# A change to a kernel

A Trainium2 kernel in raw Bass. Each change is traced through the code before it is run; then its result is given, and at the end why.

## The inputs

From the reference program:

~~~python
D_MODEL = 1024
BATCH = 1
SEQ = 256
DEPTH = 1
CHUNK = 64
EPS = 1e-6
ROPE_THETA = 10000.0
A_HEADS = 8
A_DK = 64
A_DV = 64
CONV_K = 4
B_HEADS = 8
B_KV_HEADS = 2
B_HD = 64
IDX_HEADS = 8
IDX_HD = 64
TOPK_MAX = 256
N_GROUPS = 4
EXPERTS_PER_GROUP = 4
N_EXPERTS = N_GROUPS * EXPERTS_PER_GROUP
TOPK_IN_GROUP = 2
D_EXPERT = 256
A_QK_W = A_HEADS * A_DK
A_V_W = A_HEADS * A_DV
B_Q_W = B_HEADS * B_HD
B_KV_W = B_KV_HEADS * B_HD
CONV_W = 2 * A_QK_W + A_V_W
IN_SPLITS = (
    ("a_q", A_QK_W), ("a_k", A_QK_W), ("a_v", A_V_W), ("a_z", A_V_W),
    ("a_beta", A_HEADS), ("a_alpha", A_HEADS),
    ("b_q", B_Q_W), ("b_k", B_KV_W), ("b_v", B_KV_W),
    ("i_q", IDX_HEADS * IDX_HD), ("i_k", IDX_HD), ("i_w", IDX_HEADS),
    ("gate_a", D_MODEL), ("gate_b", D_MODEL),
)
D_IN = sum(n for _, n in IN_SPLITS)
PLE_DIM = 256
HG_HEADS = 4
HG_DK = 128
HG_DV = 128
HG_KW = HG_HEADS * HG_DK
HG_VW = HG_HEADS * HG_DV
HG_CHUNK = 64
FOX_HEADS = 8
FOX_DH = 64
FOX_BLOCK = 128
def setup_inputs(seed=0):
    out = dict(first_inputs(seed))
    for name, value in second_inputs(seed + 1).items():
        if name != "x":
            out[name + "_2"] = value
    return out
def setup_inputs(seed=0):
    import zlib
    import numpy as np
    out = dict(_drawn_inputs(seed))
    spreads = {}
    factors = {'b_gate': 7.952,
     'a_norm_g': 3.815,
     'norm2_g': 2.89,
     'b_router_expert': 4.98,
     'norm_mix_g_2': 5.257,
     'hg_lb_logits_2': 8.0,
     'hg_onorm_g_2': 8.0,
     'fox_q_norm_g_2': 8.0,
     'fox_k_norm_g_2': 8.0,
     'norm_ffn_g_2': 15.409,
     'norm_ple_g_2': 200.0,
     'w_ple_gate_2': 23.808,
     'p_2': 8.0,
     'w_ple_proj_2': 8.0}
    for name, (base, spread) in spreads.items():
        noise = np.random.default_rng([zlib.crc32(name.encode()), seed]).standard_normal(out[name].shape)
        drawn = base * np.exp(spread * noise) if base else spread * noise
        out[name] = jnp.asarray(drawn.astype(out[name].dtype))
    for name, factor in factors.items():
        out[name] = (out[name] * factor).astype(out[name].dtype)
    return out
~~~

## The kernel

This version passes the check below. Parts that the changes do not touch are left out, as marked.

~~~python
from contextlib import ExitStack
import concourse.bass as bass
from concourse import mybir
F32 = mybir.dt.float32
F32R = mybir.dt.float32r
BF16 = mybir.dt.bfloat16
I32 = mybir.dt.int32
ALU = mybir.AluOpType
ACT = mybir.ActivationFunctionType
X = mybir.AxisListType.X
P = 128
S = 256
NT = S // P
DM = 1024
KD = DM // P
EPS = 1e-6
# ... lines 17 to 21 left out
Z_Z, Z_BETA, Z_ALPHA, Z_BQ, Z_BV, Z_IQ, Z_IW, TOK_W = 0, 512, 520, 528, 1168, 1296, 1872, 1880
GATE0 = TOK0 + TOK_W
TOK_BLK = 470
N_TOK_BLK = TOK_W // TOK_BLK
HEADS, HD = 8, 64
# ... lines 27 to 31 left out
HG_HEADS, HG_D = 4, 128
TOK0_2 = 1024
TOK_W2 = 2568
Z2_I, Z2_G, Z2_Q, Z2_K, Z2_V, Z2_F = 0, 512, 1024, 1536, 2048, 2560
# ... lines 36 to 43 left out
R_N1, R_N2, R_NMIX, R_NFFN, R_NPLE, R_BG, R_CONV, R_LB, R_ALL = 0, 8, 16, 24, 32, 40, 56, 104, 112
C_FIN, C_ALOG, C_DT, C_ANORM, C_RB, C_ONORM, C_FB, C_QN, C_KN, C_ALL = (
    0, 1024, 1032, 1040, 1104, 1124, 1252, 1260, 1324, 1388)
def two_block_program(nc, x, positions, norm1_g, w_in, b_gate, conv_w, a_log, dt_bias, a_norm_g,
# ... lines 48 to 54 left out
    with ctx:
        def sb(name, shape, dt=F32):
            return ctx.enter_context(nc.sbuf_tensor(name, shape, dt))
        def sem(name):
            return ctx.enter_context(nc.semaphore(name))
# ... lines 60 to 71 left out
        GATE = [add(rows_by(wi, slice(GATE0 + 256 * c, GATE0 + 256 * c + 256))) for c in range(8)]
        PROJ = [[add(rows_by(w[0], slice(512 * c, 512 * c + 512))) for w in (w_proj_a, w_proj_b)]
                for c in range(2)]
        OUT = [[add(half_rows(w_out[0], k, slice(512 * c, 512 * c + 512))) for k in range(2)]
               for c in range(2)]
# ... lines 77 to 84 left out
        TOK2 = [[add(half_rows(wi2, k, slice(TOK0_2 + 512 * b, TOK0_2 + 512 * (b + 1))))
                 for k in range(2)] for b in range(5)]
        GATE2 = [add(rows_by(wi2, slice(GATE0_2 + 256 * c, GATE0_2 + 256 * c + 256)))
                 for c in range(8)]
        PROJ2 = [[add(rows_by(w[0], slice(512 * c, 512 * c + 512)))
                  for w in (w_branch_a_2, w_branch_b_2)] for c in range(2)]
        OUT2 = [[add(half_rows(w_out_2[0], k, slice(512 * c, 512 * c + 512))) for k in range(2)]
# ... lines 92 to 100 left out
        PLEG = [[add(half_rows(w_ple_gate_2[0], k, slice(512 * c, 512 * c + 512)))
# ... lines 102 to 107 stand in the diff
        x_tok = sb("x_tok", [P, NT, DM])
        h_hi = sb("h_hi", [P, KD, S], F32R)
        h_lo = sb("h_lo", [P, KD, S], F32R)
        o_hi = sb("o_hi", [P, 8, S], F32R)
        o_lo = sb("o_lo", [P, 8, S], F32R)
# ... lines 113 to 115 left out
        ident = sb("ident", [P, P])
        upto = sb("upto", [P, P])
        after = sb("after", [P, P])
# ... lines 119 to 123 left out
        chan = sb("chan", [P, R_ALL])
        rep_row = sb("rep_row", [1, C_ALL])
        rep = sb("rep", [P, C_ALL])
# ... lines 127 to 130 left out
        small = sb("small", [P, 640])
        arena = sb("arena", [P, 18900])
        ps = ctx.enter_context(nc.psum_tensor("ps", [P, 8 * 512], F32))
        def bank(b, n=1):
            return ps[:, 512 * b:512 * (b + n)]
        def view(off, *shape):
            n = 1
            for s in shape:
                n *= s
            v = arena[:, off:off + n]
            if len(shape) == 2:
                v = v.rearrange("p (a b) -> p a b", a=shape[0])
            if len(shape) == 3:
                v = v.rearrange("p (a b c) -> p a b c", a=shape[0], b=shape[1])
            if len(shape) == 4:
                v = v.rearrange("p (a b c d) -> p a b c d", a=shape[0], b=shape[1], c=shape[2])
            return v
        def mid(ap, n):
            return ap.unsqueeze(1).broadcast_to([ap.shape[0], n, ap.shape[1]])
        def last(ap, n):
            return ap.unsqueeze(len(ap.shape)).broadcast_to(list(ap.shape) + [n])
        def split3(ap, a):
            return ap.rearrange("p (a b) -> p a b", a=a)
# ... lines 154 to 157 left out
        z_tok = view(0, NT, TOK_W)
# ... lines 159 to 167 left out
        v_new, o_tok = view(16084, NT, 512), view(4784, NT, 512)
# ... lines 169 to 174 left out
        prob = view(10800, NT, HEADS, S)
        rel = view(10800, NT, HEADS, S)
        prob_t = view(14896, 24, P)
        rt1, rt2 = view(14896, NT, 19, 32), view(16112, NT, 19, 32)
        gate = view(0, 16, S)
        ga, gb = view(4096, 4, S), view(5120, 4, S)
        comb_rep = view(0, N_EXP, S)
        act_s = view(4096, 2, 2, S)
        act_p = view(5120, 2, 2, S)
        comb_t = view(6200, S)
        sel_e = view(6500, N_EXP, P)
        z2 = view(0, NT, TOK_W2)
# ... lines 187 to 201 stand in the diff
        e_g, e_gl = split3(small[:, 96:112], 2), split3(small[:, 112:128], 2)
        nrm = split3(small[:, 128:160], 2)
        mx, nmx, den, rden = (split3(small[:, 160 + 16 * n:176 + 16 * n], 2) for n in range(4))
        top8 = small[:, 224:232]
# ... lines 206 to 220 left out
        w_high, w_ready, w_used = sem("w_high"), sem("w_ready"), sem("w_used")
# ... lines 222 to 251 left out
        (s_gate, s_merge, s_merge_hi, s_merged, s_x_ready,
         s_rl_ps, s_rlm, s_rle, s_comb, s_ct_ps, s_ct, s_cr_ps, s_cr, s_sel, s_silu, s_prod2,
         s_ahi, s_a, ) = (sem(n) for n in (
# ... lines 255 to 259 left out
        (s_hev, s_lbe, s_lbs, s_fg, s_logf, s_hd, s_he, s_hx, s_hsc_ps, s_hsc, s_hio, s_hie,
         s_hkd, s_hkt_ps, s_hkt, s_hs_ps, s_hs, s_ho_ps, s_ho) = (sem(n) for n in (
            "hg_in_sbuf", "lb_shifted", "lb_exps", "forget_ready", "log_forget_ready",
# ... lines 263 to 268 stand in the diff
            "result_ready", "result_stored"))
# ... lines 270 to 294 left out
            def step(ins):
                n_pool[0] += 1
                ins.then_inc(s_pool, 1)
                pool.wait_ge(s_pool, n_pool[0])
# ... lines 299 to 336 left out
        def _(act):
            n_act, split_at = [0], [0]
            def step(ins):
                n_act[0] += 1
                ins.then_inc(s_act, 1)
                act.wait_ge(s_act, n_act[0])
            def ahead(i):
                while split_at[0] <= min(i + SPL - 1, N_CH - 1):
                    j = split_at[0]
                    _, kt, n = chunks[j]
                    act.wait_ge(w_in_sem[j % RAW], 16 * (j // RAW + 1))
                    if j >= SPL:
                        act.wait_ge(w_used, j - SPL + 1)
                    act.activation(w_hi[:, j % SPL, 0:kt * n], raw[:, j % RAW, 0:kt * n],
                                   ACT.Copy).then_inc(w_high, 1)
                    split_at[0] += 1
# ... lines 353 to 423 left out
            def softplus(n):
                act.wait_ge(s_spe, n + 1)
                act.activation(sp2, sp2, ACT.Exp).then_inc(s_spx, 1)
                act.wait_ge(s_spl, n + 1)
                act.activation(sp3, sp3, ACT.Ln).then_inc(s_spm, 1)
# ... lines 429 to 443 left out
            for gr in range(2):
# ... lines 445 to 466 left out
                act.activation(state.rearrange("p a b -> p (a b)"), bank(3)[:, 0:128],
                               ACT.Copy).then_inc(s_st, 1)
                act.wait_ge(s_u1, gr + 1)
                for odd, b in ((0, 1), (1, 6)):
                    dst = v_new[:, 1, 256 * gr:256 * gr + 256].rearrange("p (a b d) -> p a b d", a=2, b=2)
                    act.activation(dst[:, :, odd, :], split3(bank(b)[:, 0:128], 2), ACT.Copy).then_inc(s_v1, 1)
                act.wait_ge(s_o_ps, gr + 1)
                act.activation(o_tok[:, 0, 256 * gr:256 * gr + 256], bank(4)[:, 0:256],
                               ACT.Copy).then_inc(s_o, 1)
                for odd, b in ((0, 5), (1, 7)):
                    dst = o_tok[:, 1, 256 * gr:256 * gr + 256].rearrange("p (a b d) -> p a b d", a=2, b=2)
# ... lines 478 to 487 stand in the diff
                act.wait_ge(s_ro_ps, j + 1)
                n = 2 if j < 5 else 1
                act.activation(ro_t[:, 2 * j:2 * j + n, :], split3(bank(2 + j), 2)[:, 0:n, :],
                               ACT.Copy).then_inc(s_ro, 1)
# ... lines 492 to 495 left out
            def exps(prb, src, scale, base):
                for t in range(NT):
                    act.wait_ge(s_nmx, base + t + 1)
                    for h in range(HEADS):
# ... lines 500 to 531 stand in the diff
                    ahead(PR[c][1])
                    act.wait_ge(s_merge, first + c + 1)
                    act.activation(h_hi[:, 4 * c:4 * c + 4, :], ga, ACT.Copy).then_inc(s_merge_hi, 1)
# ... lines 535 to 538 left out
            def ffn(F, first, routed):
                for e in range(len(F)):
                    ahead(F[e][0])
                    act.wait_ge(w_used, F[e][0] + 1)
                    act.activation(act_s[:, e % 2], split3(bank(4 + 2 * (e % 2)), 2),
                                   ACT.Silu).then_inc(s_silu, 1)
                    ahead(F[e][1])
                    if e == 0 and routed:
                        ahead(F[1][1])
                        act.wait_ge(s_ct_ps, 1)
                        act.activation(comb_t[0:16, :], bank(1)[0:16, 0:S], ACT.Copy).then_inc(s_ct, 1)
                        for b in range(8):
                            act.wait_ge(s_cr_ps, b + 1)
                            act.activation(comb_rep[:, 2 * b:2 * b + 2, :], split3(bank(b % 4), 2),
                                           ACT.Copy).then_inc(s_cr, 1)
                    act.wait_ge(s_prod2, first + e + 1)
# ... lines 555 to 561 stand in the diff
            ahead(EXP[0][1])
# ... lines 563 to 569 left out
            for c in range(4):
                ahead(HGQF[c])
# ... lines 572 to 620 stand in the diff
            act.dma_start(p_tok, p_2[0, 0].rearrange("(t p) d -> p t d", p=P)).then_inc(s_p, 16)
# ... lines 622 to 624 left out
            act.activation(o_hi[:, 0:2, :], split3(bank(4), 2), ACT.Copy).then_inc(s_p_hi, 1)
            for c in range(2):
                ahead(PLEG[c][0])
                ahead(PLEG[c][1])
                act.wait_ge(w_used, PLEG[c][1] + 1)
                act.activation(res[:, :, 512 * c:512 * c + 512], split3(bank(2 * c, 2), 2),
                               ACT.Sigmoid).then_inc(s_plg, 1)
        @block.tensor
        def _(pe):
# ... lines 634 to 637 left out
            def weights_still(i, outs, a_hi, a_lo):
                hi, lo = chunk(i)
                kt = chunks[i][1]
                for c, o in enumerate(outs):
                    cols = slice(P * c, P * c + P)
                    for k in range(kt):
                        pe.matmul(o, hi[:, k, cols], a_hi[:, k, :], start=(k == 0), stop=False)
                        pe.matmul(o, hi[:, k, cols], a_lo[:, k, :], start=False, stop=False)
                        last_mm = pe.matmul(o, lo[:, k, cols], a_hi[:, k, :], start=False,
                                            stop=(k == kt - 1))
                last_mm.then_inc(w_used, 1)
            def weights_move(i, outs, a_hi, a_lo, first, end):
                hi, lo = chunk(i)
                kt, n = chunks[i][1:]
                for (t, c), o in outs.items():
                    tok = slice(P * t, P * t + P)
                    cols = slice(512 * c, min(n, 512 * c + 512))
                    for k in range(kt):
                        pe.matmul(o, a_hi[:, k, tok], hi[:, k, cols], start=(first and k == 0), stop=False)
                        pe.matmul(o, a_hi[:, k, tok], lo[:, k, cols], start=False, stop=False)
                        last_mm = pe.matmul(o, a_lo[:, k, tok], hi[:, k, cols], start=False,
                                            stop=(end and k == kt - 1))
                last_mm.then_inc(w_used, 1)
# ... lines 661 to 686 left out
            def tok_block(T, b, width, base):
                if base + b >= 2:
                    pe.wait_ge(s_tok_ev, base + b - 1)
                outs = {(t, 0): bank(4 + 2 * (b % 2) + t)[:, 0:width] for t in range(NT)}
                weights_move(T[b][0], outs, h_hi, h_lo, True, False)
                weights_move(T[b][1], outs, h_hi[:, 4:8], h_lo[:, 4:8], False, True)
# ... lines 693 to 727 left out
            for gr in range(2):
# ... lines 729 to 807 left out
                for u in range(4):
                    h = 4 * gr + u
                    r = 64 * (h % 2)
                    o = bank(5 if r == 0 else 7)[:, HD * (u // 2):HD * (u // 2) + HD]
                    pe.matmul(o, q_dec_t[r:r + 64, h // 2, :], state[r:r + 64, u // 2, :],
                              start=True, stop=False)
# ... lines 814 to 828 stand in the diff
                    b = 2 * j + c
                    for t in range(NT):
                        if b < 4:
                            src = roped[:, t, 2 * b:2 * b + 2, :].rearrange("p a b -> p (a b)")
                        elif b < 6:
                            src = k_dup[:, t, b - 4].rearrange("p a b -> p (a b)")
                        elif b < 10:
                            src = roped[:, t, 2 * b - 2:2 * b, :].rearrange("p a b -> p (a b)")
                        else:
                            src = ik_dup[:, t].rearrange("p a b -> p (a b)")
# ... lines 839 to 850 left out
            for j in range(6):
# ... lines 852 to 855 left out
                for n, h in enumerate(hs):
                    r = 64 * (h % 2)
                    m = pe.matmul(split3(bank((6 + j) % 8), len(hs))[:, n, :],
# ... lines 859 to 871 stand in the diff
                for b in range(2):
                    for h in range(4 * b, 4 * b + 4):
                        r = 64 * (h % 2)
                        for t in range(NT):
                            o = split3(bank(2 + b), 2)[r:r + 64, (h // 2) % 2, P * t:P * t + P]
                            for s in range(t + 1):
                                m = pe.matmul(o, v(s, h), prb_t[:, h if t == 0 else 8 + 2 * h + s, :],
# ... lines 879 to 897 stand in the diff
                for c in range(2):
                    outs = {(t, 0): bank(2 * c + t) for t in range(NT)}
                    for k in range(2):
                        if k == 1:
                            pe.wait_ge(s_merged, 2 * n + 2)
# ... lines 903 to 910 stand in the diff
                tok = slice(P * t, P * t + P)
                for k in range(KD):
                    o = bank(0)[:, 20 * t:20 * t + 20]
                    pe.matmul(o, h_hi[:, k, tok], rt_hi[:, k, 0:20], start=(k == 0), stop=False)
# ... lines 915 to 931 left out
            def ffn(F, first, early):
                for e in range(len(F) + 1):
# ... lines 934 to 942 left out
                    if e >= 1:
                        pe.wait_ge(s_a, first + e)
                        b = 2 * ((e - 1) % 2)
                        outs = {(t, c): bank(2 * t + c) for t in range(NT) for c in range(2)}
                        weights_move(F[e - 1][2], outs, o_hi[:, b:b + 2], o_lo[:, b:b + 2],
# ... lines 948 to 950 left out
# ... lines 951 to 968 stand in the diff
# ... lines 969 to 971 left out
                for u in range(8):
                    b = bank(2 * (n % 2) + u // 4)[:, P * (u % 4):P * (u % 4) + P]
# ... lines 974 to 1005 stand in the diff
            for j in range(6):
                t = by_keys(j)[0]
                hs = heads_of(j)
                for n, h in enumerate(hs):
# ... lines 1010 to 1013 left out
                    if t == 1:
                        pe.matmul(o[:, 0:P], ones[:, :], f_mask[:, 0, h, :], start=False, stop=False)
                        pe.matmul(o[:, 0:P], upto[:, :], last(glog[:, 1, h], P),
                                  start=False, stop=False)
                    own = o[:, P * t:P * t + P]
# ... lines 1019 to 1030 stand in the diff
            pe.wait_ge(s_p, 16)
# ... lines 1032 to 1036 left out
            for c in range(2):
                outs = {(t, 0): bank(2 * c + t) for t in range(NT)}
# ... lines 1039 to 1044 left out
        def _(dve):
            n_dve, split_at = [0], [0]
            mult, add_, sub = ALU.mult, ALU.add, ALU.subtract
            def step(ins):
                n_dve[0] += 1
                ins.then_inc(s_dve, 1)
                dve.wait_ge(s_dve, n_dve[0])
            def mark(ins):
                n_dve[0] += 1
                ins.then_inc(s_dve, 1)
                return n_dve[0]
            def ahead(i):
                while split_at[0] <= min(i + SPL - 1, N_CH - 1):
                    j = split_at[0]
                    _, kt, n = chunks[j]
                    dve.wait_ge(w_high, j + 1)
                    dve.tensor_tensor(w_lo[:, j % SPL, 0:kt * n], raw[:, j % RAW, 0:kt * n],
                                      w_hi[:, j % SPL, 0:kt * n].bitcast(F32), sub).then_inc(w_ready, 1)
                    split_at[0] += 1
# ... lines 1064 to 1132 left out
            def softplus(n, ln_count):
                dve.scalar_tensor_tensor(sp2, sp1, -1.0, sp1, mult, ALU.min).then_inc(s_spe, 1)
                dve.wait_ge(s_spx, n + 1)
                dve.tensor_scalar(sp3, sp2, 1.0, None, add_).then_inc(s_spl, 1)
                dve.wait_ge(s_spm, ln_count)
                step(dve.scalar_tensor_tensor(sp1, sp1, 0.0, sp3, ALU.max, add_))
# ... lines 1139 to 1156 left out
            def h64(ap):
                return ap.rearrange("p (h d) -> p h d", d=HD)
# ... lines 1159 to 1167 left out
            for gr in range(2):
# ... lines 1169 to 1190 left out
                for n in range(1, len(LEVELS)):
                    for t in range(NT):
# ... lines 1193 to 1197 left out
                            dve.tensor_tensor(inv[:, t], inv[:, t], split3(bank(4 + t), 4), sub)
# ... lines 1199 to 1211 stand in the diff
                    ot = o[:, t].rearrange("p (h d) -> p h d", d=dim)
                    m = mark(dve.tensor_tensor(ot, ot, last(nrm[:, t, 0:heads], dim), mult))
                dve.wait_ge(s_dve, m)
# ... lines 1215 to 1226 stand in the diff
            parts = ((qk_in, 0, 10), (ix_in, 10, 19))
            def turn_by(dst, half, trig):
                for src, a, b in parts:
# ... lines 1230 to 1284 left out
            def softmax(prb, srcs, scale, base):
# ... lines 1286 to 1291 left out
                for t in range(NT):
                    k = P * (t + 1)
                    dve.wait_ge(s_exp, 8 * (base + t + 1))
                    step(dve.reciprocal(rden[:, t, 0:8], den[:, t, 0:8]))
                    dve.tensor_tensor(prb[:, t, :, 0:k], prb[:, t, :, 0:k], last(rden[:, t, 0:8], k),
                                      mult).then_inc(s_prob, 1)
            softmax(prob, lambda t: [(slice(0, 8), prob[:, t, :, 0:P * (t + 1)],
                                      lambda: dve.wait_ge(s_msk, 2 if t == 0 else 6))], HD ** -0.5, 0)
            def attention_low(n):
                for b in range(2):
                    dve.wait_ge(s_pv_hi, 2 * n + b + 1)
# ... lines 1303 to 1311 stand in the diff
                    dve.wait_ge(w_used, PR[c][1] + 1)
# ... lines 1313 to 1320 stand in the diff
                                      sub).then_inc(s_merged, 1)
                for c in range(2):
                    ahead(OU[c][0])
                    ahead(OU[c][1])
                    dve.wait_ge(w_used, OU[c][1] + 1)
                    cols = slice(512 * c, 512 * c + 512)
                    m = mark(dve.tensor_tensor(x_tok[:, :, cols], x_tok[:, :, cols], split3(bank(2 * c, 2), 2), add_))
                dve.wait_ge(s_dve, m)
                dve.nop().then_inc(s_x_ready, 1)
            def ffn(F, first, weighted):
                for e in range(len(F)):
# ... lines 1332 to 1346 left out
                    dve.wait_ge(s_ahi, first + e + 1)
                    b = 2 * (e % 2)
                    dve.tensor_tensor(o_lo[:, b:b + 2, :], act_p[:, e % 2], o_hi[:, b:b + 2, :].bitcast(F32),
                                      sub).then_inc(s_a, 1)
                ahead(F[-1][2])
# ... lines 1352 to 1358 stand in the diff
                m = mark(dve.memset(tie[:, j:j + 1], float(4 - j)))
            dve.wait_ge(s_dve, m)
            def one_hot(dst, src, top):
                step(dve.tensor_reduce(top, src, X, ALU.max))
# ... lines 1363 to 1392 left out
            l0, l1 = chan[:, R_LB:R_LB + 4], chan[:, R_LB + 4:R_LB + 8]
            step(dve.tensor_tensor(lbt, l0, l1, ALU.max))
            dve.tensor_tensor(lb, l0, lbt, sub)
# ... lines 1396 to 1404 stand in the diff
            step(dve.tensor_tensor(lb, lb, lbt, mult))
            step(dve.tensor_tensor(lbc, lbc, lbt, mult))
            dve.wait_ge(s_hev, 4)
# ... lines 1408 to 1413 left out
            step(dve.tensor_scalar(hk, hk, -1.0, 1.0, mult, add_))
            dve.nop().then_inc(s_fg, 1)
# ... lines 1416 to 1421 stand in the diff
                    s = LEVELS[n]
# ... lines 1423 to 1428 left out
                dve.copy_predicated(hsc, mid(mask, 8).bitcast(I32), split3(bank(2 * (n % 2), 2), 8)).then_inc(s_hsc, 1)
                if n < len(LEVELS):
# ... lines 1431 to 1435 left out
                    dve.tensor_tensor(half(x_op, 0), half(flat_k, 0), half(flat_e, 0), mult)
# ... lines 1437 to 1442 stand in the diff
            dve.tensor_copy(te[:, :, 1, :], tb[:, :, 1, :]).then_inc(s_hio, 1)
# ... lines 1444 to 1479 stand in the diff
            dve.wait_ge(s_p_hi, 1)
            dve.tensor_tensor(o_lo[:, 0:2, :], split3(bank(4), 2), o_hi[:, 0:2, :].bitcast(F32), sub).then_inc(s_p_ready, 1)
# ... lines 1482 to 1484 left out
            dve.wait_ge(w_used, PLEP + 1)
            for c in range(2):
# ... lines 1487 to 1489 left out
                dve.tensor_tensor(res[:, :, cols], res[:, :, cols], x_tok[:, :, cols], add_).then_inc(s_result, 1)
# ... lines 1491 to 1517 left out
~~~

## The check

Each version is built for the chip and then run in the instruction-level simulator with its race detector on. The run must end, and the outputs must be finite and agree with the reference within bounds. A version can fail by a data race, a semaphore race, a deadlock, NaN or inf, wrong values, a read of memory that it has not written, or a refusal by the build. The simulator fills memory that was never written with NaN and refuses most reads of bytes that still belong to an earlier tile.

## Change 1, to the kernel above

~~~diff
--- before.py
+++ after.py
@@ -102,6 +102,7 @@
                  for k in range(2)] for c in range(2)]
         PLEP = add(rows_by(w_ple_proj_2[0], slice(0, DM)))
         N_CH = len(chunks)
+        LVL2 = [TOK2[1 + n // 2][n % 2] for n in range(8)]
         raw = sb("raw", [P, RAW, CH])
         w_hi = sb("w_hi", [P, SPL, CH], F32R)
         w_lo = sb("w_lo", [P, SPL, CH], F32R)
@@ -187,15 +188,17 @@
         hq, hk, hb, hd, he = (view(5136 + 1024 * n, 8, P) for n in range(5))
         hx = view(10256, 2, 8, P)
         hsc = view(12304, 8, P)
-        hqb, hkd, hkd_t, hs0 = (view(13328 + 512 * n, 4, P) for n in range(4))
-        ho, hsq = view(15376, NT, 512), view(16400, NT, 512)
-        fsq = view(17424, 1024)
+        hqb, hkd, hkd_t, hs0 = (view(10256 + 512 * n, 4, P) for n in range(4))
+        ho, hsq = view(9232, NT, 512), view(8208, NT, 512)
+        fsq = view(13328, 1024)
+        gate2 = view(14352, 16, S)
         qk2_t = view(5136, 8, S)
         f_mask = view(7184, NT, HEADS, P)
         prob2 = view(9232, NT, HEADS, S)
-        prob2_t = view(13328, 24, P)
+        prob2_t = view(5136, 24, P)
         p_tok = view(8192, NT, PLE)
         res = view(4096, NT, DM)
+        nrm2 = split3(small[:, 472:504], 2)
         ssq, rms, rstd = small[:, 0:2], small[:, 2:4], small[:, 4:6]
         sp1, sp2, sp3 = split3(small[:, 16:32], 2), split3(small[:, 32:48], 2), split3(small[:, 48:64], 2)
         beta, glog = split3(small[:, 64:80], 2), split3(small[:, 80:96], 2)
@@ -263,6 +266,7 @@
             "level_distance", "level_decay", "level_operand", "level_scores_in_psum",
             "level_scores_taken", "edge_distance", "edge_decay", "edge_operands", "kd_turned",
             "kd_ready", "hg_state_in_psum", "hg_state_ready", "hg_out_in_psum", "hg_out_ready"))
+        s_ff, s_gate_ev = sem("forget_logits_in_sbuf"), sem("gate_logits_in_sbuf")
         (s_fq_ps, s_fq, s_fmask, s_fl_ps, s_p_ps, s_p_hi, s_p_ready, s_plg,          s_result, s_out) = (sem(n) for n in (
             "fox_heads_in_psum", "fox_heads_ready", "forget_operand", "fox_logits_in_psum",
             "p_turned", "p_high", "p_ready", "ple_gate_ready",
@@ -478,10 +482,10 @@
                     act.activation(dst[:, :, odd, :], split3(bank(b)[:, 0:128], 2), ACT.Copy).then_inc(s_o, 1)
             act.wait_ge(s_ors, 1)
             act.activation(nrm[:, :, 0:8], nrm[:, :, 0:8], ACT.Sqrt).then_inc(s_orr, 1)
-            def out_high(first, n):
+            def out_high(n, first_bank):
                 for b in range(2):
                     act.wait_ge(s_ot_ps, 2 * n + b + 1)
-                    act.activation(o_hi[:, first + 2 * b:first + 2 * b + 2, :], split3(bank(b), 2),
+                    act.activation(o_hi[:, 2 * b:2 * b + 2, :], split3(bank(first_bank + b), 2),
                                    ACT.Copy).then_inc(s_ohi, 1)
             out_high(0, 0)
             for j in range(6):
@@ -500,32 +504,28 @@
                         act.activation(prb[:, t, h, 0:P * (t + 1)], src(t, h), ACT.Exp,
                                        bias=nmx[:, t, h:h + 1], scale=scale,
                                        accum_out=den[:, t, h:h + 1]).then_inc(s_exp, 1)
-            def prob_tiles(dst, base):
+            def prob_tiles(dst, base, first_bank):
                 for j in range(6):
                     act.wait_ge(s_pt_ps, base + j + 1)
                     act.activation(dst[:, 4 * j:4 * j + 4, :].rearrange("p a b -> p (a b)"),
-                                   bank((4 + j) % 8), ACT.Copy).then_inc(s_pt, 1)
+                                   bank((first_bank + j) % 8), ACT.Copy).then_inc(s_pt, 1)
             def attention_high(base):
                 for b in range(2):
                     act.wait_ge(s_pv_ps, base + b + 1)
                     act.activation(o_hi[:, 4 + 2 * b:6 + 2 * b, :], split3(bank(2 + b), 2),
                                    ACT.Copy).then_inc(s_pv_hi, 1)
             exps(prob, lambda t, h: prob[:, t, h, 0:P * (t + 1)], HD ** -0.5, 0)
-            prob_tiles(prob_t, 0)
+            prob_tiles(prob_t, 0, 4)
             attention_high(0)
-            def gates(G, first, biased):
+            def gates(G):
                 for c in range(8):
                     ahead(G[c])
                     act.wait_ge(w_used, G[c] + 1)
                     src = split3(bank(4 + c % 4), 2)
-                    if biased:
-                        for j in range(2):
-                            k = R_BG + 2 * c + j
-                            act.activation(gate[:, 2 * c + j, :], src[:, j, :], ACT.Sigmoid,
-                                           bias=chan[:, k:k + 1]).then_inc(s_gate, 1)
-                    else:
-                        act.activation(gate[:, 2 * c:2 * c + 2, :], src,
-                                       ACT.Sigmoid).then_inc(s_gate, 2)
+                    for j in range(2):
+                        k = R_BG + 2 * c + j
+                        act.activation(gate[:, 2 * c + j, :], src[:, j, :], ACT.Sigmoid,
+                                       bias=chan[:, k:k + 1]).then_inc(s_gate, 1)
             def merge_high(PR, first):
                 for c in range(2):
                     ahead(PR[c][0])
@@ -555,7 +555,7 @@
                     b = 2 * (e % 2)
                     act.activation(o_hi[:, b:b + 2, :], act_p[:, e % 2], ACT.Copy).then_inc(s_ahi, 1)
                 ahead(F[-1][2])
-            gates(GATE, 0, True)
+            gates(GATE)
             merge_high(PROJ, 0)
             keep(OUT)
             norm(1, 1, R_N2)
@@ -572,49 +572,71 @@
                 act.wait_ge(w_used, HGQF[c] + 1)
                 dst = (hq if c < 2 else hk).rearrange("p a b -> p (a b)")[:, 512 * (c % 2):512 * (c % 2) + 512]
                 act.activation(dst, bank(c), ACT.Silu if c < 2 else ACT.Sigmoid).then_inc(s_hev, 1)
-            for b in range(5):
-                ahead(TOK2[b][0])
-                ahead(TOK2[b][1])
-                act.wait_ge(w_used, TOK2[b][1] + 1)
-                act.activation(z2[:, :, 512 * b:512 * b + 512], split3(bank(4 + 2 * (b % 2), 2), 2),
-                               ACT.Copy).then_inc(s_tok_ev, 1)
-            act.wait_ge(s_tok_ps, 1)
-            act.activation(z2[:, :, Z2_F:Z2_F + 8], split3(bank(0)[:, 0:16], 2),
-                           ACT.Copy).then_inc(s_tok_ev, 1)
-            act.activation(z2[:, :, Z2_G:Z2_G + 512], z2[:, :, Z2_G:Z2_G + 512],
-                           ACT.Silu).then_inc(s_zs, 1)
             act.wait_ge(s_lbs, 1)
             act.activation(small[:, 384:392], small[:, 384:392], ACT.Exp).then_inc(s_lbe, 1)
             act.wait_ge(s_fg, 1)
             act.activation(hd, hk, ACT.Ln).then_inc(s_logf, 1)
+            def tok_out(b):
+                act.wait_ge(w_used, TOK2[b][1] + 1)
+                act.activation(z2[:, :, 512 * b:512 * b + 512], split3(bank(4 + 2 * (b % 2), 2), 2),
+                               ACT.Copy).then_inc(s_tok_ev, 1)
+            def gate_out(c):
+                act.wait_ge(w_used, GATE2[c] + 1)
+                act.activation(gate2[:, 2 * c:2 * c + 2, :], split3(bank(6 + c % 2), 2),
+                               ACT.Copy).then_inc(s_gate_ev, 1)
+                if c < 7:
+                    ahead(GATE2[c + 1])
+            ahead(TOK2[0][0])
+            ahead(TOK2[0][1])
+            tok_out(0)
+            act.wait_ge(s_tok_ps, 1)
+            act.activation(z2[:, :, Z2_F:Z2_F + 8], split3(bank(6)[:, 0:16], 2),
+                           ACT.Copy).then_inc(s_ff, 1)
             for n in range(len(LEVELS)):
                 act.wait_ge(s_hd, n + 1)
                 act.activation(he, hd, ACT.Exp).then_inc(s_he, 1)
+                ahead(LVL2[n])
+                if n in (2, 4, 6):
+                    tok_out(n // 2)
             act.wait_ge(s_hio, 1)
             act.activation(he, he, ACT.Exp).then_inc(s_hie, 1)
+            softplus(1)
+            ahead(LVL2[7])
+            tok_out(4)
             act.wait_ge(s_hkt_ps, 1)
-            act.activation(hkd_t.rearrange("p a b -> p (a b)"), bank(4), ACT.Copy).then_inc(s_hkt, 1)
+            act.activation(hkd_t.rearrange("p a b -> p (a b)"), bank(0), ACT.Copy).then_inc(s_hkt, 1)
+            ahead(GATE2[0])
+            act.wait_ge(s_l2s, 2)
+            act.activation(nrm2, nrm2, ACT.Sqrt).then_inc(s_l2r, 1)
             act.wait_ge(s_hs_ps, 1)
-            act.activation(hs0.rearrange("p a b -> p (a b)"), bank(5), ACT.Copy).then_inc(s_hs, 1)
+            act.activation(hs0.rearrange("p a b -> p (a b)"), bank(1), ACT.Copy).then_inc(s_hs, 1)
+            gate_out(0)
             act.wait_ge(s_ho_ps, 1)
-            act.activation(ho, split3(bank(6, 2), 2), ACT.Copy).then_inc(s_ho, 1)
+            act.activation(ho, split3(bank(2, 2), 2), ACT.Copy).then_inc(s_ho, 1)
+            gate_out(1)
             act.wait_ge(s_ors, 2)
             act.activation(nrm[:, :, 0:4], nrm[:, :, 0:4], ACT.Sqrt).then_inc(s_orr, 1)
-            out_high(0, 1)
-            softplus(1)
-            act.wait_ge(s_l2s, 2)
-            act.activation(nrm, nrm, ACT.Sqrt).then_inc(s_l2r, 1)
+            act.activation(z2[:, :, Z2_G:Z2_G + 512], z2[:, :, Z2_G:Z2_G + 512],
+                           ACT.Silu).then_inc(s_zs, 1)
             for j in range(4):
                 act.wait_ge(s_fq_ps, j + 1)
-                act.activation(qk2_t[:, 2 * j:2 * j + 2, :], split3(bank(2 + j), 2),
+                act.activation(qk2_t[:, 2 * j:2 * j + 2, :], split3(bank((4, 5, 0, 1)[j]), 2),
                                ACT.Copy).then_inc(s_fq, 1)
+            gate_out(2)
+            out_high(1, 2)
+            gate_out(3)
+            gate_out(4)
             def logits_in_psum(t, h):
                 b, n = key_bank(t, h)
                 return split3(bank(b), 4 if t == 0 else 2)[:, n, :]
             exps(prob2, logits_in_psum, 1.0, 2)
-            prob_tiles(prob2_t, 6)
+            gate_out(5)
+            gate_out(6)
+            prob_tiles(prob2_t, 6, 0)
+            gate_out(7)
             attention_high(2)
-            gates(GATE2, 8, False)
+            ahead(PROJ2[0][0])
+            act.activation(gate2[:, :, :], gate2[:, :, :], ACT.Sigmoid).then_inc(s_gate, 16)
             merge_high(PROJ2, 2)
             keep(OUT2)
             norm(4, 3, R_NFFN)
@@ -814,15 +836,15 @@
                     m = pe.matmul(o, qk_t[:, 1, u, :], v_new[:, 1, HD * h:HD * h + HD],
                                   start=False, stop=True)
                 m.then_inc(s_o_ps, 1)
-            def turn_out(o):
+            def turn_out(o, first_bank):
                 for b in range(2):
                     for c in (2 * b, 2 * b + 1):
                         for t in range(NT):
-                            m = pe.transpose(split3(bank(b), 2)[:, c % 2, P * t:P * t + P],
+                            m = pe.transpose(split3(bank(first_bank + b), 2)[:, c % 2, P * t:P * t + P],
                                              o[:, t, P * c:P * c + P], ident[:, :])
                     m.then_inc(s_ot_ps, 1)
             pe.wait_ge(s_on, 1)
-            turn_out(o_tok)
+            turn_out(o_tok, 0)
             pe.wait_ge(s_roped, 1)
             for j in range(6):
                 for c in range(2 if j < 5 else 1):
@@ -859,13 +881,13 @@
                                   ro_t[r:r + 64, h // 2, P * t:P * t + P],
                                   ro_t[r:r + 64, 4 + h // 4, 0:P * (t + 1)], start=True, stop=True)
                 m.then_inc(s_log_ps, 1)
-            def turn_probs(prb, base):
+            def turn_probs(prb, base, first_bank):
                 for j in range(6):
                     pe.wait_ge(s_prob, base + (1 if j < 2 else 2))
                     for c in range(4):
                         n = 4 * j + c
                         src = prb[:, 0, n, 0:P] if j < 2 else prb[:, 1, (n - 8) // 2, P * (n % 2):P * (n % 2) + P]
-                        m = pe.transpose(bank((4 + j) % 8)[:, P * c:P * c + P], src, ident[:, :])
+                        m = pe.transpose(bank((first_bank + j) % 8)[:, P * c:P * c + P], src, ident[:, :])
                     m.then_inc(s_pt_ps, 1)
             def prob_times_v(prb_t, v, base):
                 pe.wait_ge(s_pt, base + 6)
@@ -879,19 +901,21 @@
                                               start=(s == 0), stop=(s == t))
                     m.then_inc(s_pv_ps, 1)
             pe.wait_ge(s_msk, 6)
-            turn_probs(prob, 0)
+            turn_probs(prob, 0, 4)
             prob_times_v(prob_t, lambda s, h: z_tok[:, s, Z_BV + HD * (h // 4):Z_BV + HD * (h // 4) + HD], 0)
-            def gates(G, first):
+            def gates(G):
                 for c in range(8):
                     if c >= 4:
-                        pe.wait_ge(s_gate, 2 * (first + c - 3))
+                        pe.wait_ge(s_gate, 2 * (c - 3))
                     b = split3(bank(4 + c % 4), 2)
                     weights_still(G[c], [b[:, 0, :], b[:, 1, :]], h_hi, h_lo)
-            def mix(PR, OU, n):
+            def mix(PR, OU, n, gates_out):
                 for c in range(2):
                     if c == 1:
-                        pe.wait_ge(s_gate, 16 * (n + 1))
+                        gates_out()
                     for j in range(2):
+                        if c == 0 and j == 1:
+                            pe.wait_ge(s_bout, 2 * n + 2)
                         outs = [split3(bank(4 * c + 2 * j + q // 2), 2)[:, q % 2, :] for q in range(4)]
                         weights_still(PR[c][j], outs, o_hi[:, 4 * j:4 * j + 4], o_lo[:, 4 * j:4 * j + 4])
                 pe.wait_ge(s_merged, 2 * n + 1)
@@ -903,8 +927,8 @@
                         weights_move(OU[c][k], outs, h_hi[:, 4 * k:4 * k + 4], h_lo[:, 4 * k:4 * k + 4],
                                          k == 0, k == 1)
             pe.wait_ge(s_bout, 2)
-            gates(GATE, 0)
-            mix(PROJ, OUT, 0)
+            gates(GATE)
+            mix(PROJ, OUT, 0, lambda: pe.wait_ge(s_gate, 16))
             turn_x(1)
             pe.wait_ge(s_rt_lo, 1)
             for t in range(NT):
@@ -951,18 +975,16 @@
             for c in range(4):
                 b = split3(bank(c), 2)
                 weights_still(HGQF[c], [b[:, 0, :], b[:, 1, :]], h_hi, h_lo)
-            for b in range(5):
-                tok_block(TOK2, b, 512, N_TOK_BLK)
-            pe.wait_ge(s_hev, 4)
+            tok_block(TOK2, 0, 512, N_TOK_BLK)
             for t in range(NT):
                 tok = slice(P * t, P * t + P)
                 for k in range(KD):
-                    o = bank(0)[:, 8 * t:8 * t + 8]
+                    o = bank(6)[:, 8 * t:8 * t + 8]
                     pe.matmul(o, h_hi[:, k, tok], rt_hi[:, k, 20:28], start=(k == 0), stop=False)
                     pe.matmul(o, h_hi[:, k, tok], rt_lo[:, k, 20:28], start=False, stop=False)
                     m = pe.matmul(o, h_lo[:, k, tok], rt_hi[:, k, 20:28], start=False, stop=(k == KD - 1))
             m.then_inc(s_tok_ps, 1)
-            pe.wait_ge(s_tok_ev, N_TOK_BLK + 6)
+            pe.wait_ge(s_hev, 4)
             pe.wait_ge(s_fg, 2)
             for n in range(len(LEVELS) + 1):
                 if n:
@@ -974,32 +996,52 @@
                     left, right = (hk[:, u, :], hq[:, u, :]) if n == 0 else (hx[:, n % 2, u, :],) * 2
                     m = pe.matmul(b, left, right, start=True, stop=True)
                 m.then_inc(s_hsc_ps, 1)
+                b, k = 1 + n // 2, n % 2
+                if n == 0:
+                    pe.wait_ge(s_ff, 1)
+                elif k == 0:
+                    pe.wait_ge(s_tok_ev, N_TOK_BLK + b - 1)
+                outs = {(t, 0): bank(4 + 2 * (b % 2) + t) for t in range(NT)}
+                weights_move(LVL2[n], outs, h_hi[:, 4 * k:4 * k + 4], h_lo[:, 4 * k:4 * k + 4],
+                             k == 0, k == 1)
+            def gate_chunk(c):
+                if c >= 2:
+                    pe.wait_ge(s_gate_ev, c - 1)
+                b = split3(bank(6 + c % 2), 2)
+                weights_still(GATE2[c], [b[:, 0, :], b[:, 1, :]], h_hi, h_lo)
             pe.wait_ge(s_hkd, 1)
             for h in range(HG_HEADS):
-                m = pe.transpose(bank(4)[:, P * h:P * h + P], hkd[:, h, :], ident[:, :])
+                m = pe.transpose(bank(0)[:, P * h:P * h + P], hkd[:, h, :], ident[:, :])
             m.then_inc(s_hkt_ps, 1)
+            pe.wait_ge(s_tok_ev, N_TOK_BLK + 4)
+            gate_chunk(0)
             pe.wait_ge(s_hkt, 1)
             for h in range(HG_HEADS):
-                m = pe.matmul(bank(5)[:, P * h:P * h + P], hkd_t[:, h, :],
+                m = pe.matmul(bank(1)[:, P * h:P * h + P], hkd_t[:, h, :],
                               z2[:, 0, Z2_I + P * h:Z2_I + P * h + P], start=True, stop=True)
             m.then_inc(s_hs_ps, 1)
+            gate_chunk(1)
             pe.wait_ge(s_hs, 1)
             pe.wait_ge(s_hsc, 8)
             for h in range(HG_HEADS):
                 v = [z2[:, t, Z2_I + P * h:Z2_I + P * h + P] for t in range(NT)]
-                pe.matmul(bank(6)[:, P * h:P * h + P], hsc[:, 2 * h, :], v[0], start=True, stop=True)
-                pe.matmul(bank(7)[:, P * h:P * h + P], hqb[:, h, :], hs0[:, h, :], start=True, stop=False)
-                m = pe.matmul(bank(7)[:, P * h:P * h + P], hsc[:, 2 * h + 1, :], v[1], start=False, stop=True)
+                pe.matmul(bank(2)[:, P * h:P * h + P], hsc[:, 2 * h, :], v[0], start=True, stop=True)
+                pe.matmul(bank(3)[:, P * h:P * h + P], hqb[:, h, :], hs0[:, h, :], start=True, stop=False)
+                m = pe.matmul(bank(3)[:, P * h:P * h + P], hsc[:, 2 * h + 1, :], v[1], start=False, stop=True)
             m.then_inc(s_ho_ps, 1)
-            pe.wait_ge(s_on, 2)
-            turn_out(ho)
+            gate_chunk(2)
             pe.wait_ge(s_qn, 3)
+            pe.wait_ge(s_tok_ev, N_TOK_BLK + 5)
             for j in range(4):
                 for c in range(4):
                     b, t = 2 * j + c // 2, c % 2
-                    m = pe.transpose(bank(2 + j)[:, P * c:P * c + P],
+                    m = pe.transpose(bank((4, 5, 0, 1)[j])[:, P * c:P * c + P],
                                      z2[:, t, Z2_Q + P * b:Z2_Q + P * b + P], ident[:, :])
                 m.then_inc(s_fq_ps, 1)
+            gate_chunk(3)
+            pe.wait_ge(s_on, 2)
+            turn_out(ho, 2)
+            gate_chunk(4)
             pe.wait_ge(s_fq, 4)
             pe.wait_ge(s_fmask, 1)
             pe.wait_ge(s_o_ready, 4)
@@ -1019,12 +1061,12 @@
                     pe.matmul(own, upto[:, :], f_mask[:, t, h, :], start=False, stop=False)
                     m = pe.matmul(own, ident_bf[:, :], future_bf[:, :], start=False, stop=True)
                 m.then_inc(s_fl_ps, 1)
-            pe.wait_ge(s_prob, 4)
-            turn_probs(prob2, 2)
+            gate_chunk(5)
+            gate_chunk(6)
+            turn_probs(prob2, 2, 0)
+            gate_chunk(7)
             prob_times_v(prob2_t, lambda s, h: z2[:, s, Z2_V + HD * h:Z2_V + HD * h + HD], 6)
-            pe.wait_ge(s_bout, 4)
-            gates(GATE2, 8)
-            mix(PROJ2, OUT2, 1)
+            mix(PROJ2, OUT2, 1, lambda: pe.wait_ge(s_gate_ev, 8))
             turn_x(3)
             ffn(FFN, N_EXP, False)
             turn_x(4)
@@ -1199,13 +1241,14 @@
                         dve.tensor_tensor(inv_t[:, t], inv_t[:, t], split3(bank(6 + t), 4),
                                           sub).then_inc(s_inv, 1)
                         dve.wait_ge(s_inv, k)
-            def o_norm(o, o_sq, n, heads, dim, gain, z, k):
+            def o_norm(o, o_sq, n, heads, dim, gain, z, middle):
                 o3 = o.rearrange("p t (h d) -> p (t h) d", d=dim)
                 dve.wait_ge(s_o if n == 0 else s_ho, 6 if n == 0 else 1)
                 step(dve.tensor_tensor(o_sq, o, o, mult))
                 nr = nrm[:, :, 0:heads]
                 step(dve.tensor_reduce(nr, o_sq.rearrange("p t (h d) -> p t h d", d=dim), X, add_))
                 dve.tensor_scalar(nr, nr, 1.0 / dim, EPS, mult, add_).then_inc(s_ors, 1)
+                middle()
                 dve.wait_ge(s_orr, n + 1)
                 step(dve.reciprocal(nr, nr))
                 for t in range(NT):
@@ -1215,12 +1258,14 @@
                 step(dve.tensor_tensor(o3, o3, mid(gain, 2 * heads), mult))
                 dve.wait_ge(s_zs, n + 1)
                 dve.tensor_tensor(o, o, z, mult).then_inc(s_on, 1)
+            def out_low(n, first_bank):
                 for b in range(2):
                     dve.wait_ge(s_ohi, 2 * n + b + 1)
-                    dve.tensor_tensor(o_lo[:, 2 * b:2 * b + 2, :], split3(bank(b), 2),
+                    dve.tensor_tensor(o_lo[:, 2 * b:2 * b + 2, :], split3(bank(first_bank + b), 2),
                                       o_hi[:, 2 * b:2 * b + 2, :].bitcast(F32), sub).then_inc(s_o_ready, 1)
             o_norm(o_tok, view(14036, NT, 512), 0, HEADS, HD, rep[:, C_ANORM:C_ANORM + HD],
-                   z_tok[:, :, Z_Z:Z_Z + 512], 0)
+                   z_tok[:, :, Z_Z:Z_Z + 512], lambda: None)
+            out_low(0, 0)
             dve.wait_ge(s_sin, 1)
             qk_in = z_tok[:, :, Z_BQ:Z_BV].rearrange("p t (h d) -> p t h d", d=HD)
             ix_in = z_tok[:, :, Z_IQ:Z_IW].rearrange("p t (h d) -> p t h d", d=HD)
@@ -1303,9 +1348,7 @@
                     dve.tensor_tensor(o_lo[:, 4 + 2 * b:6 + 2 * b, :], split3(bank(2 + b), 2),
                                       o_hi[:, 4 + 2 * b:6 + 2 * b, :].bitcast(F32), sub).then_inc(s_bout, 1)
             attention_low(0)
-            def mix(G, PR, OU, n):
-                for c in range(8):
-                    ahead(G[c])
+            def mix(PR, OU, n):
                 for c in range(2):
                     ahead(PR[c][0])
                     ahead(PR[c][1])
@@ -1313,8 +1356,9 @@
                     dve.wait_ge(s_gate, 16 * (n + 1))
                     if c:
                         dve.wait_ge(s_merged, 2 * n + 1)
-                    dve.tensor_tensor(ga, gate[:, 4 * c:4 * c + 4], split3(bank(4 * c, 2), 4), mult)
-                    step(dve.tensor_tensor(gb, gate[:, 8 + 4 * c:12 + 4 * c], split3(bank(4 * c + 2, 2), 4), mult))
+                    g = (gate, gate2)[n]
+                    dve.tensor_tensor(ga, g[:, 4 * c:4 * c + 4], split3(bank(4 * c, 2), 4), mult)
+                    step(dve.tensor_tensor(gb, g[:, 8 + 4 * c:12 + 4 * c], split3(bank(4 * c + 2, 2), 4), mult))
                     dve.tensor_tensor(ga, ga, gb, add_).then_inc(s_merge, 1)
                     dve.wait_ge(s_merge_hi, 2 * n + c + 1)
                     dve.tensor_tensor(h_lo[:, 4 * c:4 * c + 4, :], ga, h_hi[:, 4 * c:4 * c + 4, :].bitcast(F32),
@@ -1352,7 +1396,9 @@
                 dve.wait_ge(w_used, F[-1][2] + 1)
                 step(dve.tensor_tensor(x_tok[:, :, :], x_tok[:, :, :], split3(bank(0, 4), 2), add_))
                 dve.nop().then_inc(s_x_ready, 1)
-            mix(GATE, PROJ, OUT, 0)
+            for c in range(8):
+                ahead(GATE[c])
+            mix(PROJ, OUT, 0)
             norm(1, 1, R_N2)
             ahead(EXP[0][1])
             for j in range(4):
@@ -1396,9 +1442,6 @@
             dve.tensor_tensor(lbc, l1, lbt, sub).then_inc(s_lbs, 1)
             for c in range(4):
                 ahead(HGQF[c])
-            for b in range(5):
-                ahead(TOK2[b][0])
-                ahead(TOK2[b][1])
             dve.wait_ge(s_lbe, 1)
             step(dve.tensor_tensor(lbt, lb, lbc, add_))
             step(dve.reciprocal(lbt, lbt))
@@ -1416,6 +1459,8 @@
             for u in range(8):
                 m = mark(dve.tensor_tensor_scan(hb[:, u, :], ones[:, :], hd[:, u, :], 0.0, mult, add_))
             dve.wait_ge(s_dve, m)
+            ahead(TOK2[0][0])
+            ahead(TOK2[0][1])
             flat_b, flat_d, flat_e, flat_k, flat_q = (v.rearrange("p a b -> p (a b)") for v in (hb, hd, he, hk, hq))
             for n in range(len(LEVELS) + 1):
                 if n < len(LEVELS):
@@ -1437,6 +1482,7 @@
                     dve.tensor_tensor(half(x_op, 1), half(flat_q, 1), half(flat_e, 1), mult).then_inc(s_hx, 1)
                     if n + 1 == len(LEVELS):
                         dve.wait_ge(s_hx, n + 1)
+                    ahead(LVL2[n])
             by_tile = [v.rearrange("p (h t) i -> p h t i", t=2) for v in (hb, he, hk, hq)]
             tb, te, tk, tq = by_tile
             dve.tensor_tensor(te[:, :, 0, :], tb[:, :, 0, P - 1:P].broadcast_to([P, HG_HEADS, P]), tb[:, :, 0, :], sub)
@@ -1444,36 +1490,48 @@
             dve.wait_ge(s_hie, 1)
             dve.tensor_tensor(hqb, tq[:, :, 1, :], te[:, :, 1, :], mult)
             dve.tensor_tensor(hkd, tk[:, :, 0, :], te[:, :, 0, :], mult).then_inc(s_hkd, 1)
-            o_norm(ho, hsq, 1, HG_HEADS, HG_D, rep[:, C_ONORM:C_ONORM + HG_D], z2[:, :, Z2_G:Z2_G + 512], 1)
+            dve.wait_ge(s_ff, 1)
             step(dve.tensor_tensor(sp1, z2[:, :, Z2_F:Z2_F + 8], mid(rep[:, C_FB:C_FB + 8], 2), add_))
             step(dve.tensor_scalar(sp1, sp1, -1.0, None, mult))
             softplus(1, 3)
+            ahead(LVL2[7])
             step(dve.tensor_scalar(glog, sp1, -1.0, None, mult))
-            for t in range(NT):
-                m = dve.tensor_tensor(f_mask[:, t], mid(after[:, :], 8), last(glog[:, t], P), mult)
-            m.then_inc(s_fmask, 1)
+            dve.wait_ge(s_tok_ev, N_TOK_BLK + 4)
             for t in range(NT):
                 qk = z2[:, t, Z2_Q:Z2_V]
                 step(dve.tensor_tensor(fsq, qk, qk, mult))
-                step(dve.tensor_reduce(nrm[:, t, :], h64(fsq), X, add_))
-            dve.tensor_scalar(nrm, nrm, 1.0 / HD, EPS, mult, add_).then_inc(s_l2s, 1)
+                step(dve.tensor_reduce(nrm2[:, t, :], h64(fsq), X, add_))
+            dve.tensor_scalar(nrm2, nrm2, 1.0 / HD, EPS, mult, add_).then_inc(s_l2s, 1)
+            ahead(GATE2[0])
             dve.wait_ge(s_l2r, 2)
-            step(dve.reciprocal(nrm_all, nrm_all))
-            step(dve.tensor_scalar(nrm[:, :, 0:8], nrm[:, :, 0:8], HD ** -0.5, None, mult))
+            step(dve.reciprocal(nrm2, nrm2))
+            step(dve.tensor_scalar(nrm2[:, :, 0:8], nrm2[:, :, 0:8], HD ** -0.5, None, mult))
             for t in range(NT):
                 qk = h64(z2[:, t, Z2_Q:Z2_V])
-                m = mark(dve.tensor_tensor(qk, qk, last(nrm[:, t, :], HD), mult))
+                m = mark(dve.tensor_tensor(qk, qk, last(nrm2[:, t, :], HD), mult))
             dve.wait_ge(s_dve, m)
             for t in range(NT):
                 for first, c in ((Z2_Q, C_QN), (Z2_K, C_KN)):
                     v = h64(z2[:, t, first:first + 512])
                     m = dve.tensor_tensor(v, v, mid(rep[:, c:c + HD], 8), mult)
             m.then_inc(s_qn, 1)
+            ahead(GATE2[1])
+            o_norm(ho, hsq, 1, HG_HEADS, HG_D, rep[:, C_ONORM:C_ONORM + HG_D], z2[:, :, Z2_G:Z2_G + 512],
+                   lambda: ahead(GATE2[2]))
+            for t in range(NT):
+                m = dve.tensor_tensor(f_mask[:, t], mid(after[:, :], 8), last(glog[:, t], P), mult)
+            m.then_inc(s_fmask, 1)
+            ahead(GATE2[3])
+            out_low(1, 2)
+            ahead(GATE2[4])
+            ahead(GATE2[5])
             softmax(prob2, lambda t: [(by_keys(j)[1], split3(bank(j), len(heads_of(j))),
                                        lambda j=j: dve.wait_ge(s_fl_ps, j + 1))
                                       for j in range(6) if by_keys(j)[0] == t], 1.0, 2)
+            ahead(GATE2[6])
+            ahead(GATE2[7])
             attention_low(1)
-            mix(GATE2, PROJ2, OUT2, 1)
+            mix(PROJ2, OUT2, 1)
             norm(4, 3, R_NFFN)
             ffn(FFN, N_EXP, False)
             norm(5, 4, R_NPLE)
~~~

### Trace

1. Hunks in order.
 - `LVL2`: chunks TOK2[1..4], halves alternating.
 - Views: `hqb, hkd, hkd_t, hs0` at 10256..12304; `ho` 9232, `hsq` 8208, `fsq` 13328; new `gate2` 14352..18448; `prob2_t` 5136..8208; `nrm2` = small[472:504].
 - New semaphores `s_ff`, `s_gate_ev`.
 - ACT: `out_high` and `prob_tiles` take a bank; `gates` always biased; `tok_out` and `gate_out` spread through the second block; one late in-place Sigmoid of `gate2` with `s_gate` +16.
 - PE: forget logits move to bank 6; TOK2 halves sit between levels; `gate_chunk` uses banks 6 and 7; the s_prob wait in front of `turn_probs` is removed and the s_bout wait moves.
 - DVE: `out_low` split off, q/k norm ahead of `o_norm`, `nrm2` replaces `nrm`, `aheads` spread, `mix` picks `gate2`.

2. Arena: do new overlays hit live bytes? `hqb`/`hkd` lie on hx slot 0 and `hkd_t`/`hs0` on slot 1. The last PE read of hx is level 7, and PE then does `m.then_inc(s_hsc_ps, 1)`. The wait in front of DVE's level copy is among left-out lines, but PE needs s_hkd before writing bank 0, and ACT writes `hkd_t` only after s_hkt_ps, which PE raises after level 7. `ho` equals the old `he`, whose last reader is the `hkd` multiply before s_hkd. `hsq` equals `hd`, whose last ACT read ends in s_he. `f_mask` 7184..9232 covers hsq, and the reduce of hsq is stepped. `prob2_t` covers `qk2_t` and f_mask tile 0; ACT writes it after s_pt_ps, which follows all logit matmuls on PE, and the Trainium skill's TensorE page says matmuls complete in program order. These close.

3. `gate2` ends at 18448, below 18900, the same end as the old `fsq`. `nrm2` ends at 504, below 640. Other owners of small[472:504] would be in left-out lines.

4. Token blocks. First-block s_tok_ev total is 4. tok_out(0) makes 5. n=0 writes banks 6, 7 after s_ff, which ends the read of bank 6. n=2 (b=2) waits 5 for banks 4, 5. n=4 waits 6, given at ACT n=2 once LVL2[1] is used. n=6 waits 7, given at ACT n=4. After the loop, gate_chunk(0) waits 8, from tok_out(3) at ACT n=6. tok_out(4) makes 9, which PE awaits before transposing into banks 4 and 5. The counts agree.

5. Does the `ahead` interleaving lock up? ahead(i) on ACT needs chunk i-1 used. First level: LVL2[0] needs TOK2[0][1], used before s_tok_ps. Middle: ACT n=4 needs LVL2[3] used; PE uses it after scores 3, with w_ready from DVE's n=1. Last: LVL2[7] follows scores 7, and DVE's ahead comes after softplus, which ACT serves before its own ahead(LVL2[7]). No cycle.

6. Gate chunks. gate_chunk(0) needs DVE ahead(GATE2[0]), placed after s_l2s; ACT reaches its own ahead(GATE2[0]) before waiting on s_l2s. gate_chunk(1) follows s_qn, needing only s_l2r. gate_chunk(2) waits s_gate_ev 1, and ACT passes gate_out(1) before s_ors. gate_chunk(4) waits 3, from gate_out(2), ahead of `out_high`. gate_chunk(6) waits 5 from gate_out(4), with DVE's ahead(GATE2[6]) after softmax and ACT's in gate_out(5) after exps. gate_chunk(7) waits 6. No cycle.

7. Banks 0 to 5 in attention. q/k transposes go to 4, 5, 0, 1; s_hkt and s_hs free 0 and 1. `ho` turns through 2, 3, released by s_o_ready 4 before the logits. turn_probs writes 0..5: j<2 waits s_prob 3, j>=2 waits 4, and gate_chunk(6) already depends on DVE work queued after softmax. prob_times_v into 2, 3 waits s_pt 12. In `mix`, j=0 uses banks 0, 1, j=1 uses 2, 3 after s_bout 4, and c=1 uses 4..7 after s_gate_ev 8. Closed.

8. Counts: s_gate is 16 from block one plus 16 from one Sigmoid, giving 32, which `dve.wait_ge(s_gate, 16 * (n + 1))` needs at n=1. s_ot_ps 3, 4 and s_ohi 3, 4 match.

9. ACT reading ACT's own output, Silu of z2's G columns: does anything order tok_out(1) before it? s_tok_ev 6 is awaited by PE at n=4, and ACT later waits on PE results (w_used for tok_out(3)). Ordered through another engine.

10. The Sigmoid: `act.activation(gate2[:, :, :], gate2[:, :, :], ACT.Sigmoid).then_inc(s_gate, 16)`. It reads all 16 slices, written by the eight gate_out copies. gate_out(0..5) raise s_gate_ev to 6, which PE awaits at gate_chunk(7), and ACT then waits on that chunk's w_used. gate_out(6) is followed by prob_tiles copies; their s_pt 12 gates prob_times_v, and ACT waits on s_pv_ps, so it too is ordered.

11. gate_out(7) writes slices 14, 15 (columns 17936..18448) and raises s_gate_ev to 8. Between it and the Sigmoid ACT waits on: s_pv_ps 3 and 4, which depend on s_pt 12, raised before gate_out(7); and, in `ahead(PROJ2[0][0])`, w_used for GATE2[7], raised before prob_times_v, plus w_in_sem for a chunk whose raw slot was freed by an earlier conversion. ACT never waits on s_gate_ev; its only waiter at 8 is PE in `mix`, on the c=1 trip.

12. Does queue order alone cover that read? ACT issues in order, but issue is not completion. The Trainium skill's VectorE page finds same-engine read-after-write unsafe without a semaphore and reports a ScalarE accumulator output read stale as the next op's scale. The kernel carries a `step` on ACT that waits on its own increment, and DVE waits on its own s_inv and s_merged before reuse. Here no such wait exists, so the write of slices 14, 15 and the read are unordered. The intervening copies raise s_pv_hi and w_high, but ACT does not wait on those either.

13. Weighing: arena, banks, counts and deadlock checks close. The remaining fault is the ACT read-after-write on gate2 slices 14, 15, present on every schedule since no semaphore lies between. Values would likely come out right in a plain run, so the forecast is a report from the race detector. The residual doubt is whether it accepts ScalarE program order for this pair.

Verdict before the run: it fails with a data race (chance of passing: 30 in 100).

### Result

The version failed with a data race.

~~~text
RaceCondition: Single-core race (core 0)
READ(arena) without proper synchronization with prior op WRITE(arena) which is Activation instruction #411, but this READ is only synchronized with Activation instructions through #410.
Prior Instruction I-1306 : ACT Activation wait:S[w_used]>=100 out=[dt.float32@arena_set+17936:[[18900, 128], [1, 512]]] in=[dt.float32@ps_set+3584:[[4096, 128], [1, 512]], 0, 1, 0] func=ActivationFunctionType.Copy  update:S[gate_logits_in_sbuf]++1
Current Instruction I-1314 : ACT Activation out=[dt.float32@arena_set+14352:[[18900, 128], [1, 4096]]] in=[dt.float32@arena_set+14352:[[18900, 128], [1, 4096]], 0, 1, 0] func=ActivationFunctionType.Sigmoid  update:S[gate_ready]+=16
~~~

## Trying a fix

Steps 11 and 12 found it. I-1306, on `w_used` 100 at arena 17936, is `gate_out(7)`, Activation #411; I-1314 is the Sigmoid over 14352 to 18448, synchronized only through #410. ACT needs a wait for `s_gate_ev` 8; the other same-engine reads are ordered through PE.

~~~diff
--- before.py
+++ after.py
@@ -637,4 +637,5 @@
             attention_high(2)
             ahead(PROJ2[0][0])
+            act.wait_ge(s_gate_ev, 8)
             act.activation(gate2[:, :, :], gate2[:, :, :], ACT.Sigmoid).then_inc(s_gate, 16)
             merge_high(PROJ2, 2)
~~~

The eighth increment of `s_gate_ev` comes with the copy of slices 14 and 15, so the wait orders that write before the Sigmoid. All eight increments precede the wait on ACT, so it adds no cycle, and no later increment exists. No count or space changes. What remains is a second fault in the merge and layers after this point, which the first run did not reach; the banks and arena ranges there appear ordered. Chance of passing: 90 in 100.

The patched version passed the check.

The pass confirms that the missing wait was the fault and that the later merge and layers hold in the simulator; the patched version was not run on a chip. The patch cures the race: the Sigmoid now starts only after the eight gate copies are complete. No part of the change is undone.

## Why change 1 failed

The rule, which the check's report applies to this pair: queue order on ACT does not by itself order a read after an earlier ACT write of the same bytes; a completed wait or an explicit drain must do so. Before the change, ACT wrote each Sigmoid straight from PSUM into `gate` and never read it back; DVE, the reader, waited on `s_gate`.

The Trainium skill's VectorE page measured stale same-engine reads without a semaphore. It also says one intervening DVE op removed them. Here two `attention_high` copies and the weight copy of `ahead(PROJ2[0][0])` lie between on ScalarE, so harm on a chip is unclear.

The trace in hindsight. The forecast was right, and by the real cause: step 11 found the pair and the missing ACT wait, and step 12 supplied the rule. Steps 10 and 11 are borne out by the report, which puts the synchronized point just before the last gate copy. Steps 6 and 7 rest partly on left-out lines: `SPL` is not printed, and `ahead(GATE2[5])` already converts up to chunk `GATE2[5] + SPL - 1`, so "gate_chunk(6) already depends on DVE work queued after softmax" is false where `SPL` is 2 or more; step 6's pairing of each gate chunk with its own `ahead` has the same limit. Step 6's "gate_chunk(1) follows s_qn" is false of the order on PE, which issues that chunk before `pe.wait_ge(s_qn, 3)`; only DVE's `ahead(GATE2[1])` stands after `s_qn`. The result settles step 13's doubt: the checker does not accept ScalarE program order here. The patched version's pass bears out the deadlock and overlay checks in the simulator only.

To carry over. When per-piece operations on one engine are split into early copies and a later pass over the whole buffer on that same engine, check that the engine itself waits on the last copy's completion or has an explicit drain before the pass; another engine's wait helps only if this engine then waits on something it gates.
